# A change to a kernel

A Trainium2 kernel in raw Bass. Each change is traced through the code before it is run; then its result is given, and at the end why.

## The inputs

From the reference program:

~~~python
D_MODEL = 2048
BATCH = 1
SEQ = 256
DEPTH = 1
HEAD_DIM = 128
N_SB_HEADS = 8
N_NSA_HEADS = 8
N_NSA_KV = 2
NSA_GROUP = N_NSA_HEADS // N_NSA_KV
SB_WIDTH = N_SB_HEADS * HEAD_DIM
NSA_WIDTH = N_NSA_HEADS * HEAD_DIM
KV_WIDTH = N_NSA_KV * HEAD_DIM
MIX_WIDTH = SB_WIDTH + NSA_WIDTH
N_GATES = 3 * N_NSA_HEADS
IN_SPLITS = (SB_WIDTH, SB_WIDTH, SB_WIDTH, NSA_WIDTH, KV_WIDTH, KV_WIDTH, KV_WIDTH, KV_WIDTH, KV_WIDTH, KV_WIDTH, N_GATES)
IN_COLS = sum(IN_SPLITS)
Q_BLOCK = 128
CMP_BLOCK = 32
CMP_STRIDE = 16
CMP_HIDDEN = 256
SEL_BLOCK = 64
N_SELECT = 16
SEL_Q_CHUNK = 32
WINDOW = 512
N_BUCKETS = 32
MAX_DISTANCE = 128
PEER_HEADS = 8
PEER_N_KEYS = 128
PEER_N_EXPERTS = PEER_N_KEYS * PEER_N_KEYS
PEER_D_KEY = 256
PEER_TOPK = 16
PEER_TOKEN_CHUNK = 128
EPS = 1e-6
NEG = -1e30
BIG = 1e30
kernel_name = 'hybrid_sb_nsa_peer_layer'
_drawn_inputs = setup_inputs
def setup_inputs(seed: int = 0) -> dict:
    key = jax.random.key(seed)
    ks = jax.random.split(key, 19)
    f32 = jnp.float32
    L = DEPTH
    def nrm(k, shape, scale):
        return jax.random.normal(k, shape, f32) * scale
    def gain(k, shape):
        return 1.0 + 0.02 * jax.random.normal(k, shape, f32)
    return {
        'x': nrm(ks[0], (BATCH, SEQ, D_MODEL), 1.0),
        'norm1_g': gain(ks[1], (L, D_MODEL)),
        'w_in': nrm(ks[2], (L, D_MODEL, IN_COLS), D_MODEL ** -0.5),
        'cmp_pe': nrm(ks[3], (L, CMP_BLOCK, HEAD_DIM), 0.2),
        'cmp_k_w1': nrm(ks[4], (L, CMP_BLOCK * HEAD_DIM, CMP_HIDDEN), (CMP_BLOCK * HEAD_DIM) ** -0.5),
        'cmp_k_w2': nrm(ks[5], (L, CMP_HIDDEN, HEAD_DIM), CMP_HIDDEN ** -0.5),
        'cmp_v_w1': nrm(ks[6], (L, CMP_BLOCK * HEAD_DIM, CMP_HIDDEN), (CMP_BLOCK * HEAD_DIM) ** -0.5),
        'cmp_v_w2': nrm(ks[7], (L, CMP_HIDDEN, HEAD_DIM), CMP_HIDDEN ** -0.5),
        'q_norm_g': gain(ks[8], (L, HEAD_DIM)),
        'k_norm_g': gain(ks[9], (L, HEAD_DIM)),
        'rel_bias_table': nrm(ks[10], (N_BUCKETS, N_NSA_HEADS), 0.5),
        'sb_out_g': gain(ks[11], (L, SB_WIDTH)),
        'nsa_out_g': gain(ks[12], (L, NSA_WIDTH)),
        'w_out': nrm(ks[13], (L, MIX_WIDTH, D_MODEL), MIX_WIDTH ** -0.5),
        'norm2_g': gain(ks[14], (L, D_MODEL)),
        'peer_w_query': nrm(ks[15], (L, D_MODEL, PEER_HEADS * PEER_D_KEY), D_MODEL ** -0.5),
        'peer_sub_keys': nrm(ks[16], (L, PEER_HEADS, 2, PEER_N_KEYS, PEER_D_KEY // 2), (PEER_D_KEY // 2) ** -0.5),
        'peer_expert_u': nrm(ks[17], (L, PEER_N_EXPERTS, D_MODEL), D_MODEL ** -0.5),
        'peer_expert_v': nrm(ks[18], (L, PEER_N_EXPERTS, D_MODEL), 0.5),
    }
def setup_inputs(seed=0):
    import zlib
    import numpy as np
    out = dict(_drawn_inputs(seed))
    spreads = {}
    factors = {'q_norm_g': 3.388,
     'k_norm_g': 3.317,
     'sb_out_g': 28.928,
     'nsa_out_g': 29.453,
     'norm2_g': 16.037}
    for name, (base, spread) in spreads.items():
        noise = np.random.default_rng([zlib.crc32(name.encode()), seed]).standard_normal(out[name].shape)
        drawn = base * np.exp(spread * noise) if base else spread * noise
        out[name] = jnp.asarray(drawn.astype(out[name].dtype))
    for name, factor in factors.items():
        out[name] = (out[name] * factor).astype(out[name].dtype)
    return out
~~~

## The kernel

This version passes the check below. Parts that the changes do not touch are left out, as marked.

~~~python
from contextlib import ExitStack
import numpy as np
import concourse.bass as bass
from concourse import mybir
ALU = mybir.AluOpType
ACT = mybir.ActivationFunctionType
F32 = mybir.dt.float32
F32R = mybir.dt.float32r
U32 = mybir.dt.uint32
AX_X = mybir.AxisListType.X
P = 128
T = 256
D = 2048
TT = T // P
KC = D // P
HD = 128
# ... lines 17 to 19 left out
IN_COLS = 5656
EPS = 1e-6
# ... lines 22 to 27 left out
TOPK = 16
HP = 2 * NH
# ... lines 30 to 32 left out
N_GATES = IN_COLS - COL_GATE
G_NORM1, G_NORM2, G_MIX, G_Q, G_K, G_PE = 0, 16, 32, 48, 49, 50
G_ALL = G_PE + CMP_BLOCK
RAW = 4
SPLIT = 2
STEP = 1024
CHUNK = 512
W_IN_CHUNKS = COL_GATE // CHUNK
STEPS_PER_CHUNK = D * CHUNK // P // STEP
TAIL_STEPS = 2
TAIL_K = KC // TAIL_STEPS
W_CHUNKS = D // CHUNK
CMP_STEPS = 2 * CMP_BLOCK * HD * CMP_HIDDEN // P // STEP
CMP_L = STEP // CMP_HIDDEN
# ... lines 47 to 57 stand in the diff
BIAS_AFTER, BIAS_APART = 12, 4
BESIDE = 3
# ... lines 60 to 63 left out
HALF = STEPS_PER_CHUNK // 2
OUT_ORDER = ([(c, n) for n0 in (0, HALF) for c in range(2) for n in range(n0, n0 + HALF)] +
             [(c, n) for c in range(2, W_CHUNKS) for n in range(STEPS_PER_CHUNK)])
OUT_BANK = (5, 0, 6, 2)
X1_TURNED = {19: 0, 22: 1, 29: 2}
OUT_BESIDE = {3: 0, 6: 1, 9: 2, 12: 3}
OUT_READY = {2: 0, 4: 1, 6: 2, 9: 3, 12: 4, 15: 5}
BIG = 128 * T
HEADS = TT * NH
# ... lines 73 to 78 stand in the diff
def picks_to(t):
    return TOPK * max(n + 1 for n in range(HEADS) if place_of(n)[0] == t)
# ... lines 81 to 84 left out
RING = 8
# ... lines 86 to 103 left out
def layer(nc, x, norm1_g, w_in, cmp_pe, cmp_k_w1, cmp_k_w2, cmp_v_w1, cmp_v_w2, q_norm_g, k_norm_g,
          rel_bias_table, sb_out_g, nsa_out_g, w_out, norm2_g, peer_w_query, peer_sub_keys,
          peer_expert_u, peer_expert_v, onehot, out):
    with ExitStack() as ctx:
        at_sbuf = {}
# ... lines 109 to 112 left out
        def sem(name):
            if name not in sems:
                sems[name] = ctx.enter_context(nc.semaphore(name))
            return sems[name]
        bias_dram = nc.dram_tensor("bias_dram", [NH, SHIFTS, BIAS_W + 1], F32, kind="Internal").ap()
        big = sb("big", [P, BIG])
        raw = sb("raw", [P, RAW, STEP])
        split_hi = sb("split_hi", [P, SPLIT, STEP], F32R)
        split_lo = sb("split_lo", [P, SPLIT, STEP], F32R)
        assert at_sbuf["split_lo"] == at_sbuf["split_hi"] + 4 * SPLIT * STEP
        spare = nc.alloc_sbuf_tensor_at("spare", [P, RAW, STEP], F32, offset=at_sbuf["split_hi"])
        ht = sb("ht", [P, KC, 2 * T], F32R)
        more_rows = nc.alloc_sbuf_tensor_at("more_rows", [P, OLD_HT, D], F32, offset=at_sbuf["ht"])
        ident = sb("ident", [P, P])
        iota = sb("iota", [P, P])
        gain_cols = sb("gain_cols", [P, G_ALL])
# ... lines 129 to 136 left out
        ps = ctx.enter_context(nc.psum_tensor("ps", [P, 8, 512], F32))
        psf = ps[:, :, :].rearrange("p b n -> p (b n)")
# ... lines 139 to 143 left out
        ssq = tiny(8)
        x1_ssq = tiny(TT * W_CHUNKS)
        rstd = tiny(8)
# ... lines 147 to 162 left out
        def part(n, at=None):
            a = at_big[0] if at is None else at
            at_big[0] = a + n
            assert a + n <= BIG
            return big[:, a:a + n]
        X = part(TT * D).rearrange("p (t d) -> p t d", t=TT)
        A_PROJ = TT * D
        PROJ = part(TT * IN_COLS).rearrange("p (t n) -> p t n", t=TT)
        MIX = part(TT * D).rearrange("p (t d) -> p t d", t=TT)
        A_XN = A_PROJ + TT * IN_COLS + TT * D
        XN = part(TT * D).rearrange("p (t d) -> p t d", t=TT)
# ... lines 174 to 184 left out
        KVC = part(2 * NG * T).rearrange("p (b g n) -> p b g n", b=2, g=NG)
        W2S = part(512).rearrange("p (w n) -> p w n", w=4)
        neg_tri, neg_ones, before = part(P), part(P), part(P)
# ... lines 188 to 202 left out
        TABLE = MIX[0:N_BUCKETS, 0, 1024:1024 + NH]
        ONEHOT = MIX[0:N_BUCKETS, 1, 0:BIAS_W]
        PQT = part(HP * T, A_PROJ).rearrange("p (w n) -> p w n", w=HP)
# ... lines 206 to 208 left out
        gain_row2 = part(D)
        ring = [part(D) for _ in range(2)]
# ... lines 211 to 218 stand in the diff
        head_topi = part(2 * TOPK).bitcast(U32).rearrange("p (s k) -> p s k", s=2)
        head_topf = part(2 * TOPK).rearrange("p (s k) -> p s k", s=2)
# ... lines 221 to 230 left out
        wq_k = peer_w_query[0].rearrange("(k p) n -> p k n", p=P)
# ... lines 232 to 234 left out
        hi_done, split_done, split_free = sem("hi_done"), sem("split_done"), sem("split_free")
        acc_free = sem("acc_free")
        cmp_used = sem("cmp_used")
# ... lines 238 to 243 stand in the diff
        def turned_at(use, k):
            if use == 0:
                return (4, 6, 2, 4)[k // 4] * 512 + k % 4 * T
# ... lines 247 to 254 stand in the diff
        def query_step(m):
            c, r = divmod(m, 4 * TOPK)
            s, rest = divmod(r - 4, 5)
            return (c + 1, s) if c < W_CHUNKS - 1 and rest == 0 and 0 <= s < STEPS_PER_CHUNK else None
        QUERY_OUT = {4 * TOPK * (c - 1) + 41: c for c in range(1, W_CHUNKS)}
# ... lines 260 to 263 left out
        def _(sp):
            def load(slot, src, shape=None):
                dst = raw[:, slot, :]
                if shape:
                    dst = dst[:, 0:shape[0] * shape[1]].rearrange("p (a b) -> p a b", a=shape[0])
                sp.dma_start(dst, src).then_inc(raw_loaded[slot], 16)
            def chunk(src_k, c, signal, first):
                for s in range(STEPS_PER_CHUNK):
                    if first is not None or s >= RAW:
                        sp.wait_ge(signal, (0 if first is None else first) + s - (RAW if first is None else 0) + 1)
                    load(s % RAW, src_k[:, 2 * s:2 * s + 2, bass.ds(c * CHUNK, CHUNK)], (2, CHUNK))
# ... lines 275 to 288 left out
            for s in range(RAW, STEPS_PER_CHUNK):
                sp.wait_ge(split_done, SP_IN + s - RAW + 1)
                load(s % RAW, win_k[:, 2 * s:2 * s + 2, 0:CHUNK], (2, CHUNK))
            sp.dma_start(W_TAIL, win_k[:, :, COL_GATE:IN_COLS]).then_inc(sem("tail_loaded"), 16)
            for v, w2 in enumerate((cmp_k_w2, cmp_v_w2)):
# ... lines 294 to 299 stand in the diff
                elif s < 2 * RAW:
                    sp.wait_ge(split_free, SP_OUT + SPLIT)
                else:
                    sp.wait_ge(cmp_used, s - 2 * RAW + 1)
                w1 = (cmp_k_w1, cmp_v_w1)[s % 2][0].rearrange("(l p) n -> p l n", p=P)
                l = CMP_L * (s // 2)
                src = w1[:, l:l + CMP_L, :]
                if s // RAW % 2 == 0:
                    load(s % RAW, src, (CMP_L, CMP_HIDDEN))
                else:
                    sp.dma_start(spare[:, s % RAW, :].rearrange("p (a b) -> p a b", a=CMP_L), src).then_inc(spare_loaded[s % RAW], 16)
            for p, (c, n) in enumerate(OUT_ORDER):
                if p < RAW:
                    sp.wait_ge(cmp_used, 2 * RAW + p + 1)
# ... lines 314 to 329 stand in the diff
            sp.wait_ge(added, PICKS)
            sp.dma_start(out_rows[:, 1, V_PE:D], X[:, 1, V_PE:D]).then_inc(out_stored, 16)
            sp.wait_ge(sem("out_ready"), 2)
            sp.dma_start(out_rows[:, 1, 0:V_PE], X[:, 1, 0:V_PE]).then_inc(out_stored, 16)
            sp.wait_ge(out_stored, 16 * 3)
        @block.gpsimd
        def _(pool):
            made = sem("constants")
            pool.memset(ident[:], 0.0).then_inc(made, 1)
# ... lines 339 to 353 left out
            def power(n, v):
                pool.wait_ge(sem("mean_square"), n)
                pool.tensor_tensor(v, v, minus_half[0:v.shape[0], 0:v.shape[1]], ALU.pow).then_inc(sem("inverse_rms"), 1)
# ... lines 357 to 360 left out
            for b in range(P // SHIFTS):
                pool.wait_ge(split_done, SP_IN + BIAS_AFTER + BIAS_APART * b)
                pool.dma_start(BIAS[b * SHIFTS:(b + 1) * SHIFTS],
                               bass.AP(tensor=bias_dram.tensor, offset=P - b * SHIFTS,
                                       ap=[[BIAS_W, SHIFTS], [SHIFTS * (BIAS_W + 1), NH], [1, 384]])).then_inc(sem("bias_loaded"), 16)
            power(2, nrstd[:, 0:TT * NH])
            pool.wait_ge(sem("sb_turned"), 2)
            for v in range(2):
                pool.memset(PROJ[:, v, 0:CMP_BLOCK * 64], 0.0).then_inc(sem("blocks_cleared"), 1)
            power(3, nrstd[:, TT * NH:24])
# ... lines 371 to 377 stand in the diff
                    pool.wait_ge(dotted, n - v_before(n))
                if v_before(n) > 0:
                    pool.wait_ge(added, v_before(n))
                    pool.wait_ge(pe_added, v_before(n))
            for m in range(STEPS):
                if m < PICKS:
                    g = u_place(m)
                    if m in (0, 8):
# ... lines 386 to 391 stand in the diff
                if m >= LAG:
                    g = v_place(m - LAG)
                    ring_free(g)
                    pool.indirect_dma_start(ring[g % RING], None, v_table,
                                            bass.IndirectOffsetOnAxis(pick_row[:, m - LAG:m - LAG + 1], 0)).then_inc(gathered[g % RING], 16)
        @block.scalar
        def _(act):
            act_step = sem("act_step")
            steps = [0]
            def link(ins):
                steps[0] += 1
                ins.then_inc(act_step, 1)
                act.wait_ge(act_step, steps[0])
            def loaded_at(slot, uses):
                act.wait_ge(raw_loaded[slot], 16 * uses)
            def hi_steps(uses0, n0, a, b):
                for s in range(a, b):
                    loaded_at(s % RAW, uses0 + (s // RAW + 1))
                    act.wait_ge(split_free, n0 + s + 1)
                    act.activation(split_hi[:, s % SPLIT, :], raw[:, s % RAW, :], ACT.Copy).then_inc(hi_done, 1)
            def turned_hi(use, gain0, k0=0, k1=KC):
                for k in range(k0, k1):
# ... lines 414 to 420 stand in the diff
            def scale_rows(n, src, a=0, b=D, r=1):
                act.wait_ge(sem("inverse_rms"), n)
                act.activation(XN[:, 1, a:b], src[:, 1, a:b], ACT.Copy, scale=rstd[:, r:r + 1]).then_inc(sem("rows_normed"), 1)
            for src, row, n in ((norm2_g[0], G_NORM2, 16), (sb_out_g[0], G_MIX, 8),
                                (nsa_out_g[0], G_MIX + 8, 8), (q_norm_g[0], G_Q, 1), (k_norm_g[0], G_K, 1)):
                act.dma_start(gain_rows[row:row + n, :], src.rearrange("(a n) -> a n", n=P)).then_inc(sem("gains_loaded"), 16)
# ... lines 427 to 474 left out
            def q_out(b):
                act.wait_ge(sem("q_turned"), b + 1)
                act.activation(QT.rearrange("p h n -> p (h n)")[:, b * 1024:(b + 1) * 1024], psf[:, 0:2 * 512], ACT.Copy,
                               scale=gain_cols[:, G_Q:G_Q + 1]).then_inc(sem("q_ready"), 1)
# ... lines 479 to 481 left out
            for t in range(TT):
                v = slice(t * N_GATES, (t + 1) * N_GATES)
                act.activation(gates[:, v], ps[:, 2, T + t * N_GATES:T + (t + 1) * N_GATES], ACT.Exp,
                               scale=x_minus[:, t:t + 1]).then_inc(sem("gate_exp"), 1)
# ... lines 486 to 516 left out
            for i in range(ROUNDS + 1):
# ... lines 518 to 526 left out
                if i in (6, 8, 10, 12):
                    j = (i - 6) // 2
                    act.wait_ge(sem("cmp_p_turned"), j + 1)
                    act.activation(PCT[0:NC, 4 * j:4 * j + 4, :].rearrange("p b n -> p (b n)"), ps[0:NC, 7, :], ACT.Copy).then_inc(sem("cmp_pt"), 1)
# ... lines 531 to 533 left out
            squares(MIX[:, 1, 1024:2048], ssq[:, 3:4])
            hi_out(6)
            act.wait_ge(sem("act_squares"), 3)
# ... lines 537 to 542 stand in the diff
                    half = (p - 14) // 2
                    act.wait_ge(sem("keys_turned"), half + 1)
                    b = 4 if half else 2
# ... lines 546 to 558 stand in the diff
                act.wait_ge(head_step, (n + 1) * HEAD_OPS)
                t = place_of(n)[0]
                act.activation(v, v, ACT.Exp, scale=rstd[:, t:t + 1], accum_out=exp_sum[:, n:n + 1]).then_inc(sem("head_exp"), 1)
            def head_gelu(n):
                act.wait_ge(dotted, (n + 1) * TOPK)
                t = place_of(n)[0]
                act.activation(pick_act[:, n * TOPK:(n + 1) * TOPK], pick_dot[:, n * TOPK:(n + 1) * TOPK],
                               ACT.Gelu_apprx_tanh, scale=rstd[:, t:t + 1]).then_inc(sem("head_acted"), 1)
            def pick_diag(m):
                if m % TOPK == 0:
                    act.wait_ge(sem("head_weighted"), m // TOPK + 1)
# ... lines 570 to 587 stand in the diff
                if m >= LAG:
                    pick_diag(m - LAG)
        @block.vector
        def _(dve):
            dve_step = sem("dve_step")
            steps = [0]
            def link(ins):
                steps[0] += 1
                ins.then_inc(dve_step, 1)
                dve.wait_ge(dve_step, steps[0])
            def flag(name, n=1):
                dve.sem_inc(sem(name), n)
            def lo(slot, n, width=STEP):
                dve.wait_ge(hi_done, n + 1)
                dve.tensor_tensor(split_lo[:, slot % SPLIT, 0:width], raw[:, slot, 0:width],
                                  split_hi[:, slot % SPLIT, 0:width].bitcast(F32), ALU.subtract).then_inc(split_done, 1)
            norms = [0]
            def inverse_rms(dst, sums, n):
                norms[0] += 1
                dve.tensor_scalar(dst, sums, 1.0 / n, EPS, ALU.mult, ALU.add).then_inc(sem("mean_square"), 1)
                dve.wait_ge(sem("inverse_rms"), norms[0])
            def squares(src, dst, dump=None):
                if dump is None:
                    dump = XN[:, 0, 0:src.shape[1]]
                return dve.tensor_tensor_reduce(dump, src, src, 1.0, 0.0, ALU.mult, ALU.add, dst)
            def scale_rows(src, a=0, b=D, r=0):
                dve.tensor_scalar(XN[:, 0, a:b], src[:, 0, a:b], rstd[:, r:r + 1], None, ALU.mult).then_inc(sem("rows_normed"), 1)
            def turned_lo(use, gain0, k0=0, k1=KC):
                for k in range(k0, k1):
# ... lines 617 to 625 stand in the diff
            def to_proj(c, parity, n_end):
                dve.wait_ge(split_free, n_end + 2)
                for t in range(TT):
                    ins = dve.tensor_scalar(PROJ[:, t, bass.ds(c * CHUNK, CHUNK)], ps[:, 2 * parity + t, 0:CHUNK], x_rstd[:, t:t + 1],
                                            None, ALU.mult)
                ins.then_inc(acc_free, 1)
            dve.sem_inc(acc_free, 2)
            turned_lo(0, G_NORM1, 0, 4)
# ... lines 634 to 658 left out
                dve.tensor_scalar(nrstd[:, a:b], nssq[:, a:b], 1.0 / HD, EPS, ALU.mult, ALU.add).then_inc(sem("mean_square"), 1)
# ... lines 660 to 663 left out
                dve.wait_ge(sem("inverse_rms"), norms[0])
# ... lines 665 to 670 left out
            def blocks():
                pe = gain_cols[:, G_PE:G_ALL].unsqueeze(2).broadcast_to([P, CMP_BLOCK, NC])
                dve.wait_ge(sem("blocks_cleared"), 2)
                for v in range(2):
                    for g in range(NG):
                        src = KVC[:, v, g, :]
# ... lines 677 to 709 left out
            dve.tensor_scalar(x_rstd, ssq[:, 0:TT], 1.0 / D, EPS, ALU.mult, ALU.add).then_inc(sem("mean_square"), 1)
            dve.wait_ge(sem("inverse_rms"), norms[0])
# ... lines 712 to 742 left out
                    dve.wait_ge(sem("inverse_rms"), norms[0])
# ... lines 744 to 764 left out
            dve.tensor_scalar(rstd[:, 0:TT], ssq[:, 0:TT], 2.0 / D, EPS, ALU.mult, ALU.add).then_inc(sem("mean_square"), 1)
# ... lines 766 to 771 left out
            dve.wait_ge(sem("inverse_rms"), norms[0])
# ... lines 773 to 808 left out
                    dve.tensor_scalar(krstd[0:NC], kssq[0:NC], 1.0 / HD, EPS, ALU.mult, ALU.add).then_inc(sem("mean_square"), 1)
                if i == 1:
                    dve.wait_ge(sem("inverse_rms"), norms[0])
# ... lines 812 to 857 left out
            dve.tensor_scalar(rstd[:, TT:2 * TT], ssq[:, TT:2 * TT], 2.0 / D, EPS, ALU.mult, ALU.add).then_inc(sem("mean_square"), 1)
            lo(6 % RAW, SP_OUT + 6)
            dve.wait_ge(sem("inverse_rms"), norms[0])
            scale_rows(MIX, D // 2, D, 2)
            lo(7 % RAW, SP_OUT + 7)
            turned_lo(1, G_MIX, KC // 2, KC)
            def to_x1(c):
                dve.wait_ge(split_free, SP_OUT + OUT_ORDER.index((c, STEPS_PER_CHUNK - 1)) + 1 + 2)
# ... lines 866 to 914 stand in the diff
                def after(k):
                    dve.wait_ge(head_step, head * HEAD_OPS + k)
                lo8, hi8 = slice(0, 8), slice(8, 16)
                if part == 0:
                    dve.wait_ge(sem("scores"), head + 1)
                    for s in range(2):
                        done(dve.max(head_top[:, s, lo8], score_at(head, s)))
                elif part == 1:
# ... lines 923 to 1008 left out
            def pick_add(m):
# ... lines 1010 to 1015 left out
                v = X[:, t, V_PE:D]
                dve.scalar_tensor_tensor(out=v, in0=row[:, V_PE:D], scalar=pick_w[:, m:m + 1], in1=v, op0=ALU.mult, op1=ALU.add).then_inc(added, 1)
            def tile_out(t):
                dve.wait_ge(pe_added, picks_to(t))
                v = X[:, t, 0:V_PE]
                dve.tensor_tensor(v, v, psf[:, t * V_PE:(t + 1) * V_PE], ALU.add).then_inc(sem("out_ready"), 1)
# ... lines 1022 to 1027 stand in the diff
            dve.wait_ge(sem("first_step"), first_step[0] - 1)
            dve.max_index(head_pos[:, 8:16], head_best[:, 8:16], head_sums).then_inc(sem("first_step"), 1)
            dve.tensor_tensor(pick_exp[:, 0:TOPK], head_best, head_best[:, 0:1].broadcast_to([P, TOPK]), ALU.subtract).then_inc(sem("first_exp"), 1)
            first_rows(1)
# ... lines 1032 to 1046 stand in the diff
                    for part in parts_at(n, k):
                        head_part(n + 1, part)
# ... lines 1049 to 1059 left out
        def _(pe):
# ... lines 1061 to 1067 left out
                        ins.then_inc(sem("rows_turned"), 1)
            def gemm_step(acc, slot, ks, width, n):
                pe.wait_ge(split_done, n + 1)
                for j, k in enumerate(ks):
                    w_h = split_hi[:, slot, j * width:(j + 1) * width]
                    w_l = split_lo[:, slot, j * width:(j + 1) * width]
                    for t in range(TT):
                        h_h = ht[:, k, t * P:(t + 1) * P]
                        h_l = ht[:, k, T + t * P:T + (t + 1) * P]
# ... lines 1077 to 1081 left out
                pe.wait_ge(sem("ht_lo"), KC * use + max(2 * s + 2, 4))
            def gemm_chunk(ch, parity, n0, use):
                pe.wait_ge(acc_free, ch + 1)
                acc = [ps[:, 2 * parity + t, :] for t in range(TT)]
# ... lines 1086 to 1154 left out
                        ins.then_inc(sem("rows_turned"), 1)
            turn_x(0)
            turn_x(1)
            acc = [ps[:, t, :] for t in range(TT)]
            pe.wait_ge(acc_free, 1)
            for s in range(STEPS_PER_CHUNK):
                pe.wait_ge(sem("ht_lo"), 2 * s + 2)
# ... lines 1162 to 1202 left out
            for s in range(TAIL_STEPS):
                pe.wait_ge(split_done, SP_TAIL + s + 1)
                for j in range(TAIL_K):
                    k = TAIL_K * s + j
                    w_h = split_hi[:, s, j * N_GATES:(j + 1) * N_GATES]
                    w_l = split_lo[:, s, j * N_GATES:(j + 1) * N_GATES]
                    acc = ps[0:N_GATES, 2, 0:T]
# ... lines 1210 to 1291 left out
            pe.wait_ge(sem("ht_lo"), KC + 4)
# ... lines 1293 to 1310 left out
            pe.wait_ge(sem("ht_lo"), KC + 8)
# ... lines 1312 to 1324 left out
            turn_rows(1, 4, KC // 2, KC)
            out_step(6)
            out_step(7)
            def turn_keys(half):
                b = 4 if half else 2
# ... lines 1330 to 1344 stand in the diff
                    pe.wait_ge(sem("keys_loaded"), 16)
                    turn_keys(0)
                if p == 15:
                    pe.wait_ge(sem("x1_ready"), 1)
# ... lines 1349 to 1413 stand in the diff
            def pick_add(m):
                t = place_of(m // TOPK)[0]
                first = min(n for n in range(HEADS) if place_of(n)[0] == t) * TOPK
                row = row_here(pe, v_place(m))
                pe.wait_ge(sem("diag_made"), m + 1)
                for c in range(0, V_PE, 512):
# ... lines 1420 to 1438 stand in the diff
                    queries(*query_step(m))
# ... lines 1440 to 1464 left out
~~~

## The check

Each version is built for the chip and then run in the instruction-level simulator with its race detector on. The run must end, and the outputs must be finite and agree with the reference within bounds. A version can fail by a data race, a semaphore race, a deadlock, NaN or inf, wrong values, a read of memory that it has not written, or a refusal by the build. The simulator fills memory that was never written with NaN and refuses most reads of bytes that still belong to an earlier tile. The race detector takes semaphore waits and drains, with what follows from them, as order. Queue order serves between TensorE's matmuls and transposes, except in the row-tile case below; on another engine it does not order a compute instruction's write after an earlier compute instruction's read, whatever the distance. It also counts as data races, when nothing orders them, two engines on one PSUM bank and 32-partition quadrant, reads included; two matmuls from different row tiles of one tiling mode into one bank and quadrant; and two Pool instructions in which different Q7 cores both read or both write the same 16 partitions, the cores being counted from each operand's start partition. A wait on an engine's compute instruction covers its earlier compute instructions. Most reads of SBUF or PSUM bytes last written under another tensor's name are refused, padding included.

## Change 1, to the kernel above

~~~diff
--- before.py
+++ after.py
@@ -47,11 +47,10 @@
 RAW_IN = 0
 RAW_CMP = RAW_IN + W_IN_CHUNKS * STEPS_PER_CHUNK
 RAW_OUT = RAW_CMP + CMP_STEPS // 2
-RAW_QUERY = RAW_OUT + W_CHUNKS * STEPS_PER_CHUNK
 SP_IN = 0
 SP_TAIL = SP_IN + W_IN_CHUNKS * STEPS_PER_CHUNK
 SP_OUT = SP_TAIL + TAIL_STEPS
-SP_QUERY = SP_OUT + W_CHUNKS * STEPS_PER_CHUNK
+SP_END = SP_OUT + W_CHUNKS * STEPS_PER_CHUNK
 CH_IN, CH_TAIL = 0, W_IN_CHUNKS
 BIAS_W = 512
 SHIFTS = 16
@@ -73,6 +72,10 @@
 HEAD_STEPS = STEPS_PER_CHUNK // 2
 HEAD_K = KC // HEAD_STEPS
 HEAD_OPS = 26
+QUERY_PLACES = 3 * RAW
+QUERY_STEPS = W_CHUNKS * STEPS_PER_CHUNK
+QUERY_AT = {16 + 2 * n: n for n in range(RAW)}
+LAST_STEPS = SPLIT
 PICKS = HEADS * TOPK
 def place_of(n):
     return n // 2 % TT, 2 * (n // (2 * TT)) + n % 2
@@ -211,8 +214,8 @@
         assert at_big[0] <= A_XN
         ring += [more_rows[:, i, :] for i in range(OLD_HT)]
         ring += [key_rows, gain_row2]
-        ht2 = nc.alloc_sbuf_tensor_at("ht2", [P, KC, 2 * T], F32R, offset=at_sbuf["big"] + 4 * (A_XN + TT * D))
-        part(KC * 2 * T, A_XN + TT * D)
+        x1t = part(KC * T, A_XN + TT * D).rearrange("p (k n) -> p k n", k=KC)
+        ahead = part(RAW * STEP).rearrange("p (s n) -> p s n", s=RAW)
         head_s = part(2 * NKEYS).rearrange("p (s n) -> p s n", s=2)
         head_sums = part(TOPK * TOPK)
         head_top = part(2 * TOPK).rearrange("p (s k) -> p s k", s=2)
@@ -238,6 +241,10 @@
         out_stored = sem("out_stored")
         gathered = [sem(f"gathered{i}") for i in range(RING)]
         head_step, dotted, added, pe_added = sem("head_step"), sem("dotted"), sem("added"), sem("pe_added")
+        query_loaded = [sem(f"query_loaded{i}") for i in range(QUERY_PLACES)]
+        query_used = sem("query_used")
+        def query_place(n):
+            return (ahead, raw, spare)[n % QUERY_PLACES // RAW][:, n % RAW, :]
         def row_here(eng, g):
             eng.wait_ge(gathered[g % RING], 16 * (g // RING + 1))
             return ring[g % RING]
@@ -247,8 +254,6 @@
             if use == 1 and k >= KC // 2:
                 return (2, 3, 4, 7)[(k - KC // 2) // 2] * 512 + k % 2 * T
             return 4 * 512 + k % 4 * T
-        def turned(use):
-            return ht2 if use == 2 else ht
         def score_at(head, s):
             o = head % 2 * 2 * NKEYS + s * NKEYS
             return ps[:, 6 + head % 4 // 2, o:o + NKEYS]
@@ -294,6 +299,14 @@
                 sp.dma_start(W2S[:, 2 * v:2 * v + 2, :], w2[0].rearrange("(f p) n -> p f n", p=P)).then_inc(sem("w2_loaded"), 16)
             with sp.Fori(1, W_IN_CHUNKS) as c:
                 chunk(win_k, c, split_done, c * STEPS_PER_CHUNK - RAW)
+            def load_query(n):
+                c, q = divmod(n, STEPS_PER_CHUNK)
+                if c:
+                    src, a = wq_k[:, 2 * q:2 * q + 2, c * CHUNK:(c + 1) * CHUNK], 2
+                else:
+                    h, q = divmod(q, HEAD_STEPS)
+                    src, a = wq_k[:, HEAD_K * q:HEAD_K * (q + 1), h * 2 * HD:(h + 1) * 2 * HD], HEAD_K
+                sp.dma_start(query_place(n).rearrange("p (a b) -> p a b", a=a), src).then_inc(query_loaded[n % QUERY_PLACES], 16)
             for s in range(CMP_STEPS):
                 if s < RAW:
                     sp.wait_ge(split_done, SP_TAIL - RAW + s + 1)
@@ -314,16 +327,20 @@
                 else:
                     sp.wait_ge(split_done, SP_OUT + p - RAW + 1)
                 load(p % RAW, wout_k[:, 2 * n:2 * n + 2, c * CHUNK:(c + 1) * CHUNK], (2, CHUNK))
+                if p in QUERY_AT:
+                    load_query(QUERY_AT[p])
                 if p == 9:
                     sp.wait_ge(sem("nsa_out"), 1)
                     sp.dma_start(SK, peer_sub_keys[0].rearrange("h s n d -> n (h s) d")).then_inc(sem("keys_loaded"), 16)
                     sp.dma_start(gain_row2, norm2_g.broadcast_to([P, D])).then_inc(sem("gain_row_loaded"), 16)
-            for n in range(STEPS_PER_CHUNK):
-                h, q = divmod(n, HEAD_STEPS)
-                sp.wait_ge(split_done, SP_QUERY + n - RAW + 1)
-                load(n % RAW, wq_k[:, HEAD_K * q:HEAD_K * (q + 1), h * 2 * HD:(h + 1) * 2 * HD], (HEAD_K, 2 * HD))
-            with sp.Fori(1, W_CHUNKS) as c:
-                chunk(wq_k, c, split_done, c * STEPS_PER_CHUNK + SP_QUERY - RAW)
+            for n in range(RAW, QUERY_STEPS):
+                if n < 2 * RAW:
+                    sp.wait_ge(split_done, SP_END - 2 * RAW + n + 1)
+                elif n == 2 * RAW:
+                    sp.wait_ge(split_free, SP_END + SPLIT)
+                elif n >= QUERY_PLACES:
+                    sp.wait_ge(query_used, n - QUERY_PLACES + 1)
+                load_query(n)
             sp.wait_ge(sem("out_ready"), 1)
             sp.wait_ge(added, picks_to(0))
             sp.dma_start(out_rows[:, 0, :], X[:, 0, :]).then_inc(out_stored, 16)
@@ -371,7 +388,7 @@
             power(4, rstd[:, 0:TT])
             power(5, krstd[0:NC])
             power(6, rstd[:, TT:2 * TT])
-            power(7, rstd[:, 0:TT])
+            power(7, rstd[:, 0:1])
             def ring_free(g):
                 n = g - RING + 1
                 if n - v_before(n) > 0:
@@ -386,6 +403,12 @@
                         pool.wait_ge(sem("first_rows"), m // 8 + 1)
                     elif m % TOPK == 0:
                         pool.wait_ge(head_step, (m // TOPK + 1) * HEAD_OPS)
+                    if g == 2:
+                        pool.wait_ge(split_free, SP_END + SPLIT)
+                    if g == RING - 1:
+                        pool.wait_ge(sem("rows_gained"), TT * W_CHUNKS)
+                    if m == TOPK - 4:
+                        power(8, rstd[:, 1:2])
                     ring_free(g)
                     pool.indirect_dma_start(ring[g % RING], None, u_table,
                                             bass.IndirectOffsetOnAxis(pick_row[:, m:m + 1], 0)).then_inc(gathered[g % RING], 16)
@@ -414,7 +437,7 @@
                     if k % 2 == 0:
                         act.wait_ge(sem("rows_turned"), (KC // 2) * use + k // 2 + 1)
                     o = turned_at(use, k)
-                    act.activation(turned(use)[:, k, 0:T], psf[:, o:o + T], ACT.Copy,
+                    act.activation(ht[:, k, 0:T], psf[:, o:o + T], ACT.Copy,
                                    scale=gain_cols[:, gain0 + k:gain0 + k + 1]).then_inc(sem("ht_hi"), 1)
             def squares(src, dst):
                 act.activation(XN[:, 1, 0:src.shape[1]], src, ACT.Square, accum_out=dst).then_inc(sem("act_squares"), 1)
@@ -537,6 +560,12 @@
             scale_rows(6, MIX, D // 2, D, 3)
             hi_out(7)
             turned_hi(1, G_MIX, KC // 2, KC)
+            def x1_columns(c):
+                act.wait_ge(sem("x1_turned1"), c + 1)
+                for k in range(4 * c, 4 * c + 4):
+                    o = 5 * 512 + k % 4 * P
+                    ins = act.activation(x1t[:, k, P:T], psf[:, o:o + P], ACT.Copy, scale=gain_cols[:, G_NORM2 + k:G_NORM2 + k + 1])
+                ins.then_inc(sem("x1t_ready1"), 1)
             for p in range(8, len(OUT_ORDER)):
                 hi_out(p)
                 if p in (14, 16):
@@ -546,13 +575,9 @@
                     act.activation(SKT[:, half * NH:(half + 1) * NH, :].rearrange("p w n -> p (w n)"), psf[:, b * 512:(b + 2) * 512],
                                    ACT.Copy).then_inc(sem("keys_ready"), 1)
                 if p in X1_TURNED:
-                    c = X1_TURNED[p]
-                    turned_hi(2, G_NORM2, 4 * c, 4 * c + 4)
-            hi_steps(RAW_QUERY // RAW, SP_QUERY, 0, SPLIT)
-            turned_hi(2, G_NORM2, 12, KC)
-            hi_steps(RAW_QUERY // RAW, SP_QUERY, SPLIT, STEPS_PER_CHUNK)
+                    x1_columns(X1_TURNED[p])
             def query_out(c):
-                act.wait_ge(split_free, SP_QUERY + (c + 1) * STEPS_PER_CHUNK + 2)
+                act.wait_ge(query_used, (c + 1) * STEPS_PER_CHUNK)
                 act.activation(PQT[:, 4 * c:4 * c + 4, :].rearrange("p w n -> p (w n)"), psf[:, 4 * 512:6 * 512], ACT.Copy).then_inc(sem("pq_ready"), 1)
             def head_exp(n):
                 v = pick_exp[:, n * TOPK:(n + 1) * TOPK]
@@ -570,18 +595,21 @@
                 if m >= DIAGS:
                     act.wait_ge(pe_added, m - DIAGS + 1)
                 act.activation(diag[:, m % DIAGS, :], ident[:, :], ACT.Copy, scale=pick_w[:, m:m + 1]).then_inc(sem("diag_made"), 1)
+            for h in range(2):
+                act.wait_ge(sem("first_queries"), h + 1)
+                act.activation(PQT[:, 2 * h:2 * h + 2, 0:P], ps[:, 2 * h, 0:2 * P].rearrange("p (w n) -> p w n", w=2), ACT.Copy).then_inc(sem("pq_first"), 1)
+            x1_columns(W_CHUNKS - 1)
+            act.wait_ge(query_used, STEPS_PER_CHUNK)
+            act.activation(PQT[:, 0:4, P:T], ps[:, 1, :].rearrange("p (w n) -> p w n", w=4), ACT.Copy).then_inc(sem("pq_first"), 1)
             act.wait_ge(sem("inverse_rms"), 7)
             head_exp(0)
-            act.wait_ge(split_free, SP_QUERY + STEPS_PER_CHUNK + 2)
-            act.activation(PQT[:, 2:4, :].rearrange("p w n -> p (w n)"), ps[:, 2, :], ACT.Copy).then_inc(sem("pq_ready"), 1)
             for m in range(STEPS):
                 n, k = divmod(m, TOPK)
-                if query_step(m):
-                    c, s = query_step(m)
-                    hi_steps(c * 2 + RAW_QUERY // RAW, c * STEPS_PER_CHUNK + SP_QUERY, s, s + 1)
                 if m in QUERY_OUT:
                     query_out(QUERY_OUT[m])
                 if k == 12 and n + 1 < HEADS:
+                    if n == 1:
+                        act.wait_ge(sem("inverse_rms"), 8)
                     head_exp(n + 1)
                 if k == 1 and 0 < n <= HEADS:
                     head_gelu(n - 1)
@@ -617,9 +645,9 @@
                     o = turned_at(use, k)
                     if k % 2 == 0:
                         dve.wait_ge(sem("ht_hi"), KC * use + k + 2)
-                    dve.scalar_tensor_tensor(out=turned(use)[:, k, T:2 * T], in0=psf[:, o:o + T],
+                    dve.scalar_tensor_tensor(out=ht[:, k, T:2 * T], in0=psf[:, o:o + T],
                                              scalar=gain_cols[:, gain0 + k:gain0 + k + 1],
-                                             in1=turned(use)[:, k, 0:T].bitcast(F32), op0=ALU.mult,
+                                             in1=ht[:, k, 0:T].bitcast(F32), op0=ALU.mult,
                                              op1=ALU.subtract).then_inc(sem("ht_lo"), 1)
             def bank_pair(parity, width):
                 return ps[:, 2 * parity:2 * parity + 2, 0:width]
@@ -866,49 +894,45 @@
                 v = X[:, :, c * CHUNK:(c + 1) * CHUNK]
                 dve.tensor_tensor(v, v, ps[:, OUT_BANK[c]:OUT_BANK[c] + TT, :], ALU.add).then_inc(sem("x1_ready"), 1)
                 dve.wait_ge(sem("x1_ready"), c + 1)
-            def x1_squares(c):
-                for t in range(TT):
-                    ins = squares(X[:, t, c * CHUNK:(c + 1) * CHUNK], x1_ssq[:, t * W_CHUNKS + c:t * W_CHUNKS + c + 1],
-                                  MIX[:, t, 0:CHUNK])
-                if c == W_CHUNKS - 1:
-                    link(ins)
-            def x1_gained(c):
-                for t in range(TT):
-                    v = slice(c * CHUNK, (c + 1) * CHUNK)
-                    dve.tensor_tensor(XN[:, t, v], X[:, t, v], gain_row2[:, v], ALU.mult).then_inc(sem("rows_gained"), 1)
+            def x1_squares(c, t):
+                return squares(X[:, t, c * CHUNK:(c + 1) * CHUNK], x1_ssq[:, t * W_CHUNKS + c:t * W_CHUNKS + c + 1], MIX[:, t, 0:CHUNK])
+            def x1_mean_square(t):
+                link(dve.tensor_reduce(ssq[:, t:t + 1], x1_ssq[:, t * W_CHUNKS:(t + 1) * W_CHUNKS], AX_X, ALU.add))
+                norms[0] += 1
+                dve.tensor_scalar(rstd[:, t:t + 1], ssq[:, t:t + 1], 1.0 / D, EPS, ALU.mult, ALU.add).then_inc(sem("mean_square"), 1)
+            def x1_gained(c, t):
+                v = slice(c * CHUNK, (c + 1) * CHUNK)
+                dve.tensor_tensor(XN[:, t, v], X[:, t, v], gain_row2[:, v], ALU.mult).then_inc(sem("rows_gained"), 1)
+            def x1_columns(c):
+                dve.wait_ge(sem("x1_turned0"), c + 1)
+                gain = gain_cols[:, G_NORM2 + 4 * c:G_NORM2 + 4 * c + 4].unsqueeze(2).broadcast_to([P, 4, P])
+                dve.tensor_tensor(x1t[:, 4 * c:4 * c + 4, 0:P], ps[:, 4, :].rearrange("p (k n) -> p k n", k=4), gain, ALU.mult).then_inc(sem("x1t_ready0"), 1)
+            def last_x1(t):
+                if t:
+                    dve.wait_ge(split_free, SP_END + SPLIT)
+                else:
+                    dve.wait_ge(sem("last_out"), 1)
+                v = X[:, t, (W_CHUNKS - 1) * CHUNK:]
+                dve.tensor_tensor(v, v, ps[:, OUT_BANK[W_CHUNKS - 1] + t, :], ALU.add).then_inc(sem("x1_last"), 1)
+                dve.wait_ge(sem("x1_last"), t + 1)
             for p in range(8, len(OUT_ORDER)):
                 lo(p % RAW, SP_OUT + p)
                 if p in (13, 17, 25):
                     to_x1((13, 17, 25).index(p))
-                if p in (14, 18, 27):
-                    x1_squares((14, 18, 27).index(p))
+                for t in range(TT):
+                    if p in (14, 18, 27):
+                        x1_squares((14, 18, 27).index(p), t)
                 if p in X1_TURNED:
-                    c = X1_TURNED[p]
-                    turned_lo(2, G_NORM2, 4 * c, 4 * c + 4)
-                if p in (20, 23, 30):
-                    dve.wait_ge(sem("gain_row_loaded"), 16)
-                    x1_gained((20, 23, 30).index(p))
-            def query_sum(t):
-                dve.wait_ge(split_free, SP_QUERY + HEAD_STEPS + 2)
-                v = slice(t * P, (t + 1) * P)
-                w = slice(T + t * P, T + (t + 1) * P)
-                dve.tensor_copy(PQT[:, 0:2, v], ps[:, 0:2, w]).then_inc(sem("pq_low"), 1)
-                dve.wait_ge(sem("pq_low"), t + 1)
-                dve.tensor_tensor(PQT[:, 0:2, v], PQT[:, 0:2, v], ps[:, 0:2, v], ALU.add).then_inc(sem("pq_summed"), 1)
-            lo(0, SP_QUERY)
-            to_x1(W_CHUNKS - 1)
-            lo(1, SP_QUERY + 1)
-            turned_lo(2, G_NORM2, 12, KC)
-            lo(2, SP_QUERY + 2)
-            lo(3, SP_QUERY + 3)
-            x1_gained(W_CHUNKS - 1)
-            x1_squares(W_CHUNKS - 1)
-            lo(4 % RAW, SP_QUERY + 4)
-            link(dve.tensor_reduce(ssq[:, 0:TT], x1_ssq.rearrange("p (t c) -> p t c", t=TT), AX_X, ALU.add))
-            norms[0] += 1
-            dve.tensor_scalar(rstd[:, 0:TT], ssq[:, 0:TT], 1.0 / D, EPS, ALU.mult, ALU.add).then_inc(sem("mean_square"), 1)
-            query_sum(0)
-            lo(5 % RAW, SP_QUERY + 5)
+                    x1_columns(X1_TURNED[p])
+                for t in range(TT):
+                    if p in (20, 23, 30):
+                        dve.wait_ge(sem("gain_row_loaded"), 16)
+                        x1_gained((20, 23, 30).index(p), t)
+            last_x1(0)
+            link(x1_squares(W_CHUNKS - 1, 0))
+            x1_columns(W_CHUNKS - 1)
+            x1_mean_square(0)
+            x1_gained(W_CHUNKS - 1, 0)
             def head_part(head, part):
                 def done(ins):
                     ins.then_inc(head_step, 1)
@@ -1022,6 +1046,8 @@
             for part in range(6):
                 head_part(0, part)
             first_rows(0)
+            last_x1(1)
+            x1_gained(W_CHUNKS - 1, 1)
             dve.wait_ge(head_step, 16)
             first_step[0] += 2
             dve.max(head_best[:, 8:16], head_sums).then_inc(sem("first_step"), 1)
@@ -1032,15 +1058,11 @@
             dve.wait_ge(sem("first_exp"), 1)
             dve.wait_ge(sem("first_rows"), 2)
             dve.sem_inc(head_step, HEAD_OPS - 16)
-            query_sum(1)
-            for n in (6, 7):
-                lo(n % RAW, SP_QUERY + n)
+            link(x1_squares(W_CHUNKS - 1, 1))
+            x1_mean_square(1)
             dve.wait_ge(sem("rows_gained"), TT * W_CHUNKS)
             for m in range(STEPS):
                 n, k = divmod(m, TOPK)
-                if query_step(m):
-                    c, s = query_step(m)
-                    lo(s % RAW, SP_QUERY + c * STEPS_PER_CHUNK + s)
                 if m < PICKS:
                     pick_dot_of(m)
                 if n + 1 < HEADS:
@@ -1330,15 +1352,32 @@
                 for w in range(NH):
                     ins = pe.transpose(psf[:, b * 512 + w * P:b * 512 + (w + 1) * P], SK[:, half * NH + w, :], ident[:, :])
                 ins.then_inc(sem("keys_turned"), 1)
-            def turn_x1(c):
-                pe.wait_ge(sem("x1_ready"), c + 1)
+            def turn_x1(c, t):
+                if c < W_CHUNKS - 1:
+                    pe.wait_ge(sem("x1_ready"), c + 1)
+                else:
+                    pe.wait_ge(sem("x1_last"), t + 1)
+                if c:
+                    pe.wait_ge(sem(f"x1t_ready{t}"), c)
                 for k in range(4 * c, 4 * c + 4):
-                    for t in range(TT):
-                        o = turned_at(2, k) + t * P
-                        ins = pe.transpose(psf[:, o:o + P], X[:, t, k * P:(k + 1) * P], ident[:, :])
-                    if k % 2:
-                        ins.then_inc(sem("rows_turned"), 1)
-            for p in range(8, len(OUT_ORDER)):
+                    o = (4 + t) * 512 + k % 4 * P
+                    ins = pe.transpose(psf[:, o:o + P], X[:, t, k * P:(k + 1) * P], ident[:, :])
+                ins.then_inc(sem(f"x1_turned{t}"), 1)
+            def out_tile(p, t):
+                c, n = OUT_ORDER[p]
+                pe.wait_ge(split_done, SP_OUT + p + 1)
+                for j in range(2):
+                    k = 2 * n + j
+                    w_h = split_hi[:, p % SPLIT, j * CHUNK:(j + 1) * CHUNK]
+                    w_l = split_lo[:, p % SPLIT, j * CHUNK:(j + 1) * CHUNK]
+                    h_h = ht[:, k, t * P:(t + 1) * P]
+                    h_l = ht[:, k, T + t * P:T + (t + 1) * P]
+                    acc = ps[:, OUT_BANK[c] + t, :]
+                    pe.matmul(acc, h_h, w_h, start=k == 0, stop=False)
+                    pe.matmul(acc, h_h, w_l, start=False, stop=False)
+                    ins = pe.matmul(acc, h_l, w_h, start=False, stop=k == KC - 1)
+                return ins
+            for p in range(8, len(OUT_ORDER) - LAST_STEPS):
                 if p < 2 * STEPS_PER_CHUNK:
                     pe.wait_ge(sem("ht_lo"), KC + 2 * OUT_ORDER[p][1] + 2)
                 if p == 13:
@@ -1349,65 +1388,50 @@
                     turn_keys(1)
                 if p == 18:
                     pe.wait_ge(sem("keys_ready"), 2)
-                    turn_x1(0)
+                    for t in range(TT):
+                        turn_x1(0, t)
                 if p == 21:
-                    pe.wait_ge(sem("ht_lo"), 2 * KC + 4)
-                    turn_x1(1)
+                    for t in range(TT):
+                        turn_x1(1, t)
                 if p == 28:
-                    pe.wait_ge(sem("ht_lo"), 2 * KC + 8)
-                    turn_x1(2)
+                    for t in range(TT):
+                        turn_x1(2, t)
                 out_step(p)
-            def first_queries(n):
-                pe.wait_ge(split_done, SP_QUERY + n + 1)
-                for j in range(HEAD_K):
-                    k = HEAD_K * n + j
+            def first_queries(h, t, bank, k0=0, k1=KC):
+                for k in range(k0, k1):
+                    n = h * HEAD_STEPS + k // HEAD_K
+                    if k % HEAD_K == 0:
+                        pe.wait_ge(query_loaded[n], 16)
+                    if k % 4 == 0:
+                        pe.wait_ge(sem(f"x1t_ready{t}"), k // 4 + 1)
                     for w in range(2):
-                        o = j * 2 * HD + w * HD
-                        w_h = split_hi[:, n % SPLIT, o:o + HD]
-                        w_l = split_lo[:, n % SPLIT, o:o + HD]
-                        if k < KC - 1:
-                            pe.matmul(ps[:, w, :], w_h, ht2[:, k, :], start=k == 0, stop=False)
-                            ins = pe.matmul(ps[:, w, 0:T], w_l, ht2[:, k, 0:T], start=False, stop=False)
-                        else:
-                            pe.matmul(ps[:, w, 0:T], w_l, ht2[:, k, 0:T], start=False, stop=False)
-                            ins = pe.matmul(ps[:, w, :], w_h, ht2[:, k, :], start=False, stop=True)
-                ins.then_inc(split_free, 1)
-            def next_queries(n):
-                pe.wait_ge(split_done, SP_QUERY + n + 1)
-                for j in range(HEAD_K):
-                    k = HEAD_K * (n - HEAD_STEPS) + j
-                    for w in range(2):
-                        o = j * 2 * HD + w * HD
-                        w_h = split_hi[:, n % SPLIT, o:o + HD]
-                        w_l = split_lo[:, n % SPLIT, o:o + HD]
-                        acc = ps[:, 2, w * T:(w + 1) * T]
-                        pe.matmul(acc, w_h, ht2[:, k, 0:T], start=k == 0 and w == 0, stop=False, skip_group_check=True)
-                        pe.matmul(acc, w_l, ht2[:, k, 0:T], start=False, stop=False, skip_group_check=True)
-                        ins = pe.matmul(acc, w_h, ht2[:, k, T:2 * T], start=False, stop=k == KC - 1, skip_group_check=True)
-                ins.then_inc(split_free, 1)
+                        o = k % HEAD_K * 2 * HD + w * HD
+                        a = (2 * h * t + w) * P
+                        ins = pe.matmul(ps[:, bank, a:a + P], query_place(n)[:, o:o + HD], x1t[:, k, t * P:(t + 1) * P],
+                                        start=k == 0 and w == 0 and not (t and h), stop=k == KC - 1, skip_group_check=True)
+                    if t and k % HEAD_K == HEAD_K - 1:
+                        ins.then_inc(query_used, 1)
+                return ins
             def queries(c, n):
-                pe.wait_ge(split_done, SP_QUERY + c * STEPS_PER_CHUNK + n + 1)
+                m = c * STEPS_PER_CHUNK + n
+                pe.wait_ge(query_loaded[m % QUERY_PLACES], 16 * (m // QUERY_PLACES + 1))
                 if n == 0 and c > 1:
-                    pe.wait_ge(sem("pq_ready"), c)
+                    pe.wait_ge(sem("pq_ready"), c - 1)
                 for j in range(2):
                     k = 2 * n + j
                     for w in range(4):
                         o = j * CHUNK + w * HD
-                        w_h = split_hi[:, n % SPLIT, o:o + HD]
-                        w_l = split_lo[:, n % SPLIT, o:o + HD]
                         acc = ps[:, 4 + w // 2, w % 2 * T:(w % 2 + 1) * T]
-                        pe.matmul(acc, w_h, ht2[:, k, 0:T], start=k == 0 and w % 2 == 0, stop=False, skip_group_check=True)
-                        pe.matmul(acc, w_l, ht2[:, k, 0:T], start=False, stop=False, skip_group_check=True)
-                        ins = pe.matmul(acc, w_h, ht2[:, k, T:2 * T], start=False, stop=k == KC - 1, skip_group_check=True)
-                ins.then_inc(split_free, 1)
+                        ins = pe.matmul(acc, query_place(m)[:, o:o + HD], x1t[:, k, :], start=k == 0 and w % 2 == 0, stop=k == KC - 1, skip_group_check=True)
+                ins.then_inc(query_used, 1)
             def head_scores(head):
                 t, h = place_of(head)
                 if head >= 4:
                     pe.wait_ge(head_step, (head - 4) * HEAD_OPS + 6)
-                if h == 0:
-                    pe.wait_ge(sem("pq_summed"), t + 1)
+                if h < 2:
+                    pe.wait_ge(sem("pq_first"), 3 if t else h + 1)
                 else:
-                    pe.wait_ge(sem("pq_ready"), h // 2 + 1)
+                    pe.wait_ge(sem("pq_ready"), h // 2)
                 for s in range(2):
                     ins = pe.matmul(score_at(head, s), PQT[:, 2 * h + s, t * P:(t + 1) * P], SKT[:, 2 * h + s, :], start=True, stop=True)
                 ins.then_inc(sem("scores"), 1)
@@ -1420,19 +1444,22 @@
                     ins = pe.matmul(psf[:, t * V_PE + c:t * V_PE + c + 512], diag[:, m % DIAGS, :], row[:, c:c + 512],
                                     start=m == first, stop=m == picks_to(t) - 1)
                 ins.then_inc(pe_added, 1)
-            for n in range(HEAD_STEPS - 1):
-                pe.wait_ge(sem("ht_lo"), 2 * KC + HEAD_K * (n + 1))
-                first_queries(n)
-                if n == 0:
-                    pe.wait_ge(sem("ht_lo"), 2 * KC + 12)
-                    turn_x1(W_CHUNKS - 1)
-            pe.wait_ge(sem("ht_lo"), 3 * KC)
-            first_queries(HEAD_STEPS - 1)
+            for p in range(len(OUT_ORDER) - LAST_STEPS, len(OUT_ORDER)):
+                ins = out_tile(p, 0)
+            ins.then_inc(sem("last_out"), 1)
+            first_queries(0, 0, 0, 0, KC // 2)
+            turn_x1(W_CHUNKS - 1, 0)
+            first_queries(0, 0, 0, KC // 2, KC).then_inc(sem("first_queries"), 1)
+            for p in range(len(OUT_ORDER) - LAST_STEPS, len(OUT_ORDER)):
+                ins = out_tile(p, 1)
+                ins.then_inc(split_free, 1)
             head_scores(0)
-            pe.wait_ge(sem("x1_ready"), W_CHUNKS)
-            for n in range(HEAD_STEPS, STEPS_PER_CHUNK):
-                next_queries(n)
+            first_queries(1, 0, 2).then_inc(sem("first_queries"), 1)
             head_scores(1)
+            turn_x1(W_CHUNKS - 1, 1)
+            first_queries(0, 1, 1)
+            pe.wait_ge(sem("x1t_ready1"), W_CHUNKS)
+            first_queries(1, 1, 1)
             for m in range(STEPS):
                 n, k = divmod(m, TOPK)
                 if query_step(m):
~~~

### Trace

1. Hunks in order.
- Constants: `RAW_QUERY`/`SP_QUERY` go, `SP_END` comes, with twelve query places (`QUERY_PLACES = 3 * RAW`), `QUERY_AT` {16:0, 18:1, 20:2, 22:3} and `LAST_STEPS` 2.
- `ht2` becomes `x1t` plus `ahead`, both inside `big`.
- Semaphores `query_loaded[12]` and `query_used`; `query_place` picks `ahead`, `raw` or `spare`. `turned` goes.
- SP: `load_query`, with new waits.
- Pool: `power(7)` covers tile 0 only, `power(8)` is issued at m=12; waits added at g==2 and g==RING-1.
- ACT: `x1_columns`, `pq_first`; the query hi copies go.
- DVE: x1 work is split per tile; tile 1's last chunk moves behind head 0's first rows.
- PE: `turn_x1(c, t)`, `out_tile`, plain fp32 queries in banks 0, 1, 2, 4, 5.

2. Space. KC*T = 4096 and RAW*STEP = 4096 make 8192 floats, equal to the old KC*2*T. A_XN = 4096+11312+4096 = 19504, so `x1t` starts at 23600, `ahead` at 27696, and 31792 is reached as before. The total does not grow.

3. Names and dtypes. `raw`, `spare` and `big` are F32. Each query matmul reads `query_place(n)` and `x1t`, both F32, and writes PSUM. `spare` shares bytes with `split_hi`/`split_lo`, but query steps 8 to 11 are written there under `spare` and read under `spare`; the load waits `split_free, SP_END + SPLIT`, raised by the last `out_tile(p, 1)`. The F32R readers are then finished.

4. Does the early `ahead` load hit live data? At p=16 SP has waited `split_done` for step 12, and at p=9 it waited `nsa_out`. What the hidden parts around `KVC` hold is attention data on the printed evidence; their last readers are not all printed. No failure is shown.

5. Query trips. n=4..7 go to `raw` and wait `SP_END - 8 + n + 1`; for n=4 that is the lo of step 28, which last used slot 0. That wait covers hi too, since lo waits on it. n=8 waits `split_free`; n=9..11 follow it on SP. n=12 waits `query_used` 1, and the last, n=31, waits 20. The tile-1 first queries give 8 increments and `queries` give one per step, so the counts meet.

6. Deadlock? PE does `out_tile(p, 0)` for steps 30 and 31, raises `last_out`, and runs `first_queries` for k 0..7 on `x1t_ready0` ≤ 2. `turn_x1(3, 0)` needs `x1_last` 1, which DVE gives after `last_out`. DVE `x1_columns(3)` gives `x1t_ready0` 4. PE then does `out_tile(p, 1)` and raises `split_free` twice, so `last_x1(1)` passes later. Pool at g==7 waits `rows_gained` 8, given by `x1_gained(3, 1)` before DVE waits on a pick. `power(8)` answers a `mean_square` that DVE raises before the pick loop. No cycle appears.

7. PSUM. Tile 0's last product is in bank 2, tile 1's in bank 3 (`OUT_BANK[3]` = 2). DVE reads bank 2 after `last_out`, while PE writes banks 0, 4 and 3. PE rewrites bank 2 in `first_queries(1, 0, 2)` only after `turn_x1(3, 0)` waited on `x1_last`. Transposes use bank 4 (DVE reader) and bank 5 (ACT reader), each reuse gated by `x1t_ready{t}`. In bank 1, `start` is set only for h=0, k=0, w=0; the other columns find clear bits and overwrite, which agrees with the Trainium skill's PSUM page.

8. Moved write: `x1_squares(3, 1)`. It dumps its elementwise result into `MIX[:, t, 0:CHUNK]`. Before, both tiles' dumps ran before `head_part` of head 0, hence before any gather. Now `link(x1_squares(W_CHUNKS - 1, 1))` follows `first_rows(0)`, `first_rows(1)` and `dve.wait_ge(sem("first_rows"), 2)`. Are those bytes free then?

9. Addresses, counted from A_PROJ. `MIX` begins at 11312, so `MIX[:, 1, 0:512]` is 13360..13872. `PQT` fills 0..4096. Lines 206 to 208 are left out; what follows them is `gain_row2` (2048) and two ring rows of 2048. `SKT` and the key rows, 2048 each, are used as `big`-sized items: 16 heads-halves by 128, and `key_rows` as a ring row of D. With them `gain_row2` is at 8192, `ring[0]` at 10240..12288, `ring[1]` at 12288..14336. The tile-1 dump lies wholly within `ring[1]`.

10. How much does that depend on the hidden lines? The assert `at_big[0] <= A_XN` allows an end of 15408, so hidden parts can take at most 5168 floats. For any hidden size from 4096 to 5168, `ring[1]` starts between 12288 and 13360 and ends between 14336 and 15408, and contains 13360..13872. A size below 4096 would need `SKT` or the key rows elsewhere; after `x1t` and `ahead` only 976 floats of `big` remain, and `big`, `raw`, the split buffers and `ht` already take 192 of about 208 KiB. The overlap is therefore very probable.

11. Ring slots check: 2 + 4 rows of `more_rows` (8192 floats of `ht`) + `key_rows` + `gain_row2` = 8 = RING. The new waits fit this: g==2 protects `ht`, g==7 protects `gain_row2`. Slots 0 and 1 receive no new wait.

12. Order of the two writers. Pool's m=0..7 wait only `first_rows` ≥ 1, and `ring_free(1)` has n = 1-8+1 = -6, so no wait. The gather for slot 1 can start once the first eight rows are chosen. DVE, between `first_rows(0)` and the squares, waits on `split_free`, `x1_last`, `head_step`, `first_step`, `first_exp` and `first_rows`, none raised by a gather. `gathered[1]` is first awaited in the pick loop, after the dump. Pool does not wait for the dump before the gather either: its `rows_gained` wait comes at g==7 and `x1_gained` precedes the squares anyway. So a DMA write and a DVE write to the same 512 columns of `ring[1]` are unordered. If the dump lands last, pick 1 dots against squares instead of expert data.

13. Is tile 0's dump safe? `MIX[:, 0, 0:512]` is 11312..11824 inside `ring[0]`, but `x1_squares(3, 0)` precedes head 0's parts and is linked, so every gather follows it. Only tile 1 is exposed.

14. Weighing: no build refusal or hang shows in the printed lines. The unordered pair in step 12 exists on every schedule and should be reported before any value comparison. The forecast is a data race on `ring[1]` between the Pool gather and the DVE dump; the remaining doubt is the layout in lines 206 to 208.

Verdict before the run: it fails with a data race (chance of passing: 8 in 100).

### Result

The version failed with a data race.

~~~text
PsumBankConflict: PSUM bank conflict (core 0): PE WRITE(ps) and the earlier DVE READ(ps) both use PSUM bank 6, partitions 0-31, and nothing orders them: the earlier instruction is DVE instruction #378 and engine PE is only synchronized with DVE instructions through #369.
Prior Instruction I-5163 : DVE MatchReplace out=[dt.float32@big_set+31920:[[32768, 128], [1, 128]]] in=[dt.float32@big_set+32320:[[32768, 128], [1, 8]], dt.float32@ps_set+3200:[[4096, 128], [1, 128]]] imm_value=-3e+38  update:S[head_step]++1
Current Instruction I-9225 :  PE Matmult wait:S[pq_first]>=2 out=[dt.float32@ps_set+3328:[[4096, 128], [1, 128]]] in=[dt.float32@big_set+10496:[[32768, 128], [1, 128]], dt.float32@big_set+4608:[[32768, 128], [1, 128]]] start_tensor_calc=True stop_tensor_calc=True tile_size=(128, 128) tile_position=(0, 0) 
~~~

## Trying a fix

DVE's read at ps+3200 is `score_at(0, 1)`; PE's write at ps+3328 is `score_at(1, 0)`. Both lie in bank 6. `head_scores(1)` waits only `pq_first` 2. Formerly `next_queries` waited `split_done` for steps 6 and 7, whose `lo` followed head 0's parts; change 1 removed those waits, and the loop's too. A repair can hold each score write until the bank's previous head has given six `head_step` counts, the existing read threshold: head-1 for odd heads, head-3 for even ones from 4. `head_scores` covers every call. Steps 8 to 12's dump needs mending too: the message puts `SKT` at 10240, so `ring[1]` starts between 16384 and 17456 and contains the dump at 17456; the last 512 columns of `MIX` likely lie beyond it.

~~~diff
--- before.py
+++ after.py
@@ -896,5 +896,5 @@
                 dve.wait_ge(sem("x1_ready"), c + 1)
             def x1_squares(c, t):
-                return squares(X[:, t, c * CHUNK:(c + 1) * CHUNK], x1_ssq[:, t * W_CHUNKS + c:t * W_CHUNKS + c + 1], MIX[:, t, 0:CHUNK])
+                return squares(X[:, t, c * CHUNK:(c + 1) * CHUNK], x1_ssq[:, t * W_CHUNKS + c:t * W_CHUNKS + c + 1], MIX[:, t, D - CHUNK:D])
             def x1_mean_square(t):
                 link(dve.tensor_reduce(ssq[:, t:t + 1], x1_ssq[:, t * W_CHUNKS:(t + 1) * W_CHUNKS], AX_X, ALU.add))
@@ -1427,6 +1427,6 @@
             def head_scores(head):
                 t, h = place_of(head)
-                if head >= 4:
-                    pe.wait_ge(head_step, (head - 4) * HEAD_OPS + 6)
+                if head % 2 or head >= 4:
+                    pe.wait_ge(head_step, (head - (1 if head % 2 else 3)) * HEAD_OPS + 6)
                 if h < 2:
                     pe.wait_ge(sem("pq_first"), 3 if t else h + 1)
~~~

PE cannot write head 1 into bank 6 before DVE's six reads of head 0, and those need only `scores` 1, already given. Later pairs get the same order. Tile 1's dump moves to 18992..19504, likely past `ring[1]`; tile 0's stays linked ahead of every gather. Risks are a cycle through the left-out calls of `head_scores` in the pick loop, a left-out layout, or another order that the removed splits supplied. A pass is more likely than not. Chance of passing: 77 in 100.

The patched version passed the check.

The run confirms the two hunks together in the simulator; the patched version was not run on a chip. The score wait cures the bank fault and keeps the change, giving up PE running ahead of head 0's reads. For later heads its waits may repeat order in left-out loop lines. Neither hunk is proven alone, and "likely lie beyond it", on the dump's new place, guesses at left-out lines.

## Why change 1 failed

The rule comes from the Trainium skill's PSUM page: two engines on one bank and quadrant collide even at disjoint columns, with an error and wrong reads, so separate halves of a bank do not protect two heads.

`head_scores(1)` had no wait of its own on DVE's reads of head 0's scores; before change 1, the waits of `next_queries` for the query splits ordered it by the way. A chip would be harmed if the two overlap in time.

The trace in hindsight. The verdict was right, but the run reported another race than the one forecast: steps 12 and 14 rest on `ring[1]`, while the message names bank 6, which step 7 never listed.

Step 7 is false in "while PE writes banks 0, 4 and 3": between `last_out` and `x1_last` 1, PE writes only bank 0. Step 12 is false in "wait only `first_rows` ≥ 1": g==2 and g==7 wait for more.

The second fault is likely real, but no run showed it. The message fits step 9's guess at the layout. The patched version moves tile 1's dump to 14896..15408, counted from A_PROJ, past step 9's end of `ring[1]` at 14336. Steps 9 and 10 rested on left-out lines.

To carry over. When a change removes waits, list which accesses by different engines to one PSUM bank and quadrant those waits ordered, and check that what remains still orders each pair, reads and disjoint columns included.
